# A change to a kernel

A Trainium2 kernel in raw Bass. Each change is traced through the code before it is run; then its result is given, and at the end why.

## The inputs

From the reference program:

~~~python
D_MODEL = 1024
BATCH = 1
SEQ = 256
DEPTH = 1
HEAD_DIM = 128
DSA_HEADS = 4
MOBA_HEADS = 4
IDX_HEADS = 8
IDX_DIM = 64
DSA_TOPK_MAX = 256
MOBA_BLOCK = 256
MOBA_TOPK = 3
D_FF = -(-8 * D_MODEL // 768) * 256
ROPE_THETA = 10000.0
EPS = 1e-6
NEG = -1e30
DSA_Q_BLOCK = 128
MOBA_Q_BLOCK = 32
DSA_W = DSA_HEADS * HEAD_DIM
MOBA_W = MOBA_HEADS * HEAD_DIM
IN_SIZES = (DSA_W, DSA_W, DSA_W, IDX_HEADS * IDX_DIM, IDX_DIM, IDX_HEADS,
            MOBA_W, MOBA_W, MOBA_W, D_MODEL, D_MODEL)
IN_W = sum(IN_SIZES)
N_MOD = 6
DEPTH_2 = 2
N_A_LAYERS = DEPTH_2 // 2
N_B_LAYERS = DEPTH_2 - N_A_LAYERS
D_FF_2 = 2816
CONV_WIDTH = 3
N_HEADS = 16
HEAD_DIM_2 = D_MODEL // N_HEADS
N_KV_GROUPS = 4
HEADS_PER_GROUP = N_HEADS // N_KV_GROUPS
CMP_BLOCK = 32
CMP_STRIDE = 16
CMP_HIDDEN = 4 * HEAD_DIM_2
SEL_BLOCK = 64
N_SELECT = 16
WINDOW = 512
N_BRANCH = 3
N_KV_SLOTS = 6
QUERY_CHUNK = 32
FORCE_SCORE = 1e9
MASK_SCORE = -1e30
_drawn_inputs = setup_inputs
def setup_inputs(seed=0):
    out = dict(first_inputs(seed))
    for name, value in second_inputs(seed + 1).items():
        if name != "x":
            out[name + "_2"] = value
    return out
def setup_inputs(seed=0):
    import zlib
    import numpy as np
    out = dict(_drawn_inputs(seed))
    spreads = {}
    factors = {'g_mix_norm': 3.996,
     'g_ffn_norm': 2.802,
     'g_q_dsa': 8.0,
     'g_k_dsa': 8.0,
     'g_q_moba': 8.0,
     'g_k_moba': 8.0,
     'ffn_norm_2': 4.331,
     'kv_norm_2': 8.0,
     'cmp_pos_2': 3.219,
     'cmp_b1_2': 61.434,
     'k_norm_2': 8.0,
     'q_norm_2': 8.0}
    for name, (base, spread) in spreads.items():
        noise = np.random.default_rng([zlib.crc32(name.encode()), seed]).standard_normal(out[name].shape)
        drawn = base * np.exp(spread * noise) if base else spread * noise
        out[name] = __import__('jax').numpy.asarray(drawn.astype(out[name].dtype))
    for name, factor in factors.items():
        out[name] = (out[name] * factor).astype(out[name].dtype)
    return out
~~~

## The kernel

This version passes the check below. Parts that the changes do not touch are left out, as marked.

~~~python
from contextlib import ExitStack
import numpy as np
import concourse.bass as bass
from concourse import mybir
ALU = mybir.AluOpType
ACT = mybir.ActivationFunctionType
F32 = mybir.dt.float32
F32R = mybir.dt.float32r
AX = mybir.AxisListType
P = 128
T = 256
TT = T // P
D = 1024
KT = D // P
FF = 2816
GC = 256
NJ = FF // GC
UNIT = 2048
RING = 3
EARLY = 6
HD = 128
NH = 4
IH, ID = 8, 64
TOPK = 64
NQ, DH, NG = 16, 64, 4
CB, CS = 32, 16
NC = (T - CB) // CS + 1
EPS = 1e-6
NEG = -1e30
TAKEN = -3e38
HI_SCALE = (IH ** -0.5) * (ID ** -0.5)
C_ID, C_ONE, C_COSH, C_SINH = 0, 128, 256, 512
C_COSI, C_SINI, C_MASK, C_CM, C_CV, C_END = 768, 896, 1024, 1280, 1312, 1344
# ... lines 34 to 53 left out
def make_plan():
    plan, units = [], []
    def add(kind, **a):
        item = dict(a, kind=kind)
        plan.append(item)
        return item
    def lin(stage, chunk, parts, extra=(), before_evac=()):
        for part in range(parts):
            add("lin", stage=stage, chunk=chunk, part=part, parts=parts, unit=len(units))
            units.append((stage, chunk, part))
            for e in extra[part:part + 1]:
                for a in e:
                    plan.extend(a)
        plan.extend(before_evac)
        add("evac", stage=stage, chunk=chunk)
    def tgroup(stage, n, **a):
        return [dict(a, kind="tp", stage=stage, g=g) for g in range(n)]
    def ffn(f, stage, norm, last=False):
        add("ffn", f=f, stage=stage, norm=norm, last=last, unit=len(units))
        for j in range(NJ + 1):
            if j < NJ:
                units.extend([(stage, j, 0), (stage, j, 1)])
            if j > 0:
                units.append((stage + "_d", j - 1, 0))
    def norm(n, plain):
        if plain:
            plan.extend(tgroup("norm", 4, norm=n))
            add("square")
        else:
            add("square")
            add("scale_x", norm=n)
            plan.extend(tgroup("normf", 4, norm=n))
    def attention(items, slots):
        steps = []
        for i in range(len(items) + 2):
            s = []
            if i < len(items):
                s += [dict(items[i], kind="qk"), dict(items[i], kind="sm")]
            if 1 <= i <= len(items):
                s.append(dict(items[i - 1], kind="tp", stage="p", g=0))
            if i >= 2:
                s.append(dict(items[i - 2], kind="pv"))
            steps.append(s)
        return [steps[k * len(steps) // slots:(k + 1) * len(steps) // slots] for k in range(slots)]
    def part(stage, chunk, number, parts, after=(), inside=()):
        subs = len(inside) if inside else 1
        for q in range(subs):
            add("lin", stage=stage, chunk=chunk, part=number, parts=parts, unit=len(units), sub=q, subs=subs)
            if inside:
                plan.extend(inside[q])
        units.append((stage, chunk, number))
        for a in after:
            plan.extend(a)
        add("then split", unit=len(units) - 1)
    def evac(stage, chunk=0):
        return [dict(kind="evac", stage=stage, chunk=chunk)]
    def mod(m, half):
        return [dict(kind="mod", m=m, half=half)]
    def mod_sum(m):
        return [dict(kind="tp", stage="mod", g=m)]
    def topk(tt, piece):
        return [dict(kind="topk", tt=tt, piece=piece)]
    def spread(steps, parts):
        n = 4 * parts
        quarters = [sum(steps[k * len(steps) // n:(k + 1) * len(steps) // n], []) for k in range(n)]
        return [quarters[4 * p_:4 * p_ + 4] for p_ in range(parts)]
    index = [[[dict(kind="ix", tt=tt, pair=pr)] for pr in range(4)] for tt in range(TT)]
    add("init")
    plan.extend(mod(1, 0) + mod(1, 1) + mod(0, 0) + mod(0, 1) + mod_sum(1))
    add("square")
    plan.extend(mod(2, 0) + mod(2, 1))
    add("scale_x", norm=0)
# ... lines 126 to 175 left out
    for j in range(4):
        add("glu", j=j, unit=len(units))
        units.extend([("cv", j, 0), ("cv", j, 1)])
    for c in range(2):
        lin("cb", c, 2)
# ... lines 181 to 192 left out
    for s in range(2):
        add("xp", s=s)
        lin("cm", s, 2)
        plan.append(dict(kind="tp", stage="hc", g=0, c=s))
        add("cmp", s=s)
    plan.append(dict(kind="tp", stage="kc", g=0))
    norm(7, True)
    lin("qg", 0, 2)
# ... lines 201 to 203 left out
    for tt in range(TT):
        add("cs", tt=tt)
        plan.append(dict(kind="tp", stage="pc", g=0, c=tt, tt=tt))
        add("co_", tt=tt)
    att = [dict(b=b, h=h, tt=tt) for h in range(NQ) for tt in range(TT) for b in ("sel", "win")]
# ... lines 209 to 216 left out
    def split(upto):
        nonlocal s
        while s <= upto and s < len(units):
            full.append(dict(kind="split", unit=s))
            s += 1
    for item in plan:
        if item["kind"] == "lin" and item["unit"] == 0:
            split(RING - 1)
        if item["kind"] == "then split":
            split(item["unit"] + RING)
            continue
        full.append(item)
        if item["kind"] == "lin" and "sub" not in item:
            split(item["unit"] + RING)
        if item["kind"] == "glu":
            split(item["unit"] + 1 + RING)
        if item["kind"] == "ffn":
            n = 3 * NJ
            item["have"] = s
            s = min(item["unit"] + n + RING, len(units))
    count = {}
    def number(key, n=1):
        count[key] = count.get(key, 0) + n
        return count[key] - n
    raw = []
    unit_raw, pair_after, pi_of = {}, {}, {}
    last_p = None
    for item in full:
        k = item["kind"]
        item["n"] = number("kind " + k)
        if k == "split":
            unit_raw[item["unit"]] = len(raw)
            raw.append(("unit", item["unit"]))
        if k == "mod":
            item["raw"] = len(raw)
            item["by"] = "pool" if item["m"] >= 4 else "dve" if item["m"] else "pe"
            item["of"] = number("mod by " + item["by"])
            raw.append(("mod", item["m"], item["half"], item["by"], item["of"]))
        if k == "lin" and item["part"] == 0 and item.get("sub", 0) == 0:
            pi_of[item["stage"], item["chunk"]] = item["pi"] = number("pi")
# ... lines 257 to 277 left out
        if k == "ffn":
            item["tg"], item["hl"], item["gi"] = number("tg", NJ), number("hl", NJ), number("gi", NJ)
            for u in range(item["have"], min(item["unit"] + 3 * NJ + RING, len(units))):
                unit_raw[u] = len(raw)
                raw.append(("unit", u))
        if k == "glu":
            item["tg"], item["gi"] = number("tg"), number("gi")
# ... lines 285 to 289 left out
    for item in full:
# ... lines 291 to 306 left out
    freed = [("raw_done", r[1] + 1) if r[0] == "unit" else ("mod_used_" + r[3], r[4] + 1) for r in raw]
    return full, units, raw, unit_raw, find, pair_after, freed
def turn(r):
    return (r - EARLY) // RING + 1
PAIRED = ("norm", "normf", "o", "merged", "on")
def two_block_program(nc, A, out):
    plan, units, raws, unit_raw, find, pair_after, freed = make_plan()
    def rows(w):
        return w.rearrange("(k p) n -> p k n", p=P)
# ... lines 316 to 321 left out
    def unit_source(u):
        stage, c, part = units[u]
        ks = slice(4 * part, 4 * part + 4)
        if stage in in_at:
# ... lines 326 to 346 left out
    with ExitStack() as ctx:
        def sb(name, shape, dt=F32):
            return ctx.enter_context(nc.sbuf_tensor(name, [P, *shape], dt))
        sems = {}
        def sem(name):
            if name not in sems:
                sems[name] = ctx.enter_context(nc.semaphore(name))
            return sems[name]
        raw = sb("raw_ring", [RING, UNIT])
# ... lines 356 to 389 left out
        def carve(*shape):
            n = int(np.prod(shape))
            v = arena[:, used[0]:used[0] + n]
            used[0] += n
            assert used[0] <= arena_size, (used[0], arena_size)
            if len(shape) == 1:
                return v
            names = "abcd"[:len(shape)]
            return v.rearrange(f"p ({' '.join(names)}) -> p {' '.join(names)}",
                               **{k: s for k, s in zip(names[1:], shape[1:])})
# ... lines 400 to 406 left out
        q_t, k_t = carve(NH, T), carve(NH, T)
        early_at.append(used[0])
        v_s = carve(TT, 512)
        qi_t = carve(4, T)
# ... lines 411 to 413 left out
        sig = carve(TT, 2, D)
        early_at.append(used[0])
        gt = carve(2, D)
        b_row = arena[:, 0:D]
        acc = carve(2, 512)
        pq = carve(TT, 512)
        early_at.append(used[0])
        ro = carve(TT, 512)
        score = carve(TT, T)
# ... lines 423 to 467 left out
        bank = [ctx.enter_context(nc.psum_tensor(f"bank{b}", [P, 512], F32)) for b in range(8)]
        def mask_of(item):
            if item["b"] == "dsa":
                return mask_d[:, item["tt"], 0:P * (item["tt"] + 1)]
            return const[:, C_MASK + P * (1 - item["tt"]):C_MASK + 2 * P]
        def wait_group(eng, tg):
            eng.wait_ge(sem(f"t_free{tg % 2}"), tg // 2 + 1)
        def wait_bank(eng, tg):
            if tg >= 2:
                eng.wait_ge(sem(f"t_free{tg % 2}"), tg // 2)
        def wait_pair(eng, pi):
            eng.wait_ge(sem(f"pair_free{pi % 2}"), pair_after[pi])
        def wait_product(eng, stage, chunk):
            eng.wait_ge(sem("unit_used"), find["unit", stage, chunk] + 1)
# ... lines 482 to 484 left out
        def unit_view(ring, u, shape):
            v = ring[:, u % RING, 0:int(np.prod(shape))]
            names = "abc"[:len(shape)]
            return v.rearrange(f"p ({' '.join(names)}) -> p {' '.join(names)}",
                               **{k: s for k, s in zip(names[1:], shape[1:])})
        def unit_size(u):
            return unit_source(u)[1]
        class Tick:
            def __init__(self, eng, name):
                self.eng, self.sem, self.count = eng, sem(name), 0
            def __call__(self, ins):
                ins.then_inc(self.sem, 1)
                self.count += 1
                return self.count
            def wait(self, n=None):
                self.eng.wait_ge(self.sem, self.count if n is None else n)
            def step(self, ins):
                self(ins)
                self.wait()
        def ffn_loop(item):
            return (3, 3 if item["last"] else 4)
# ... lines 506 to 541 left out
        def _(sp):
            def fill(slot, words, src):
                v, full = raw[:, slot, 0:words], sem(f"raw_full{slot}")
                if len(src.shape) == 3:
                    sp.dma_start(v.rearrange("p (k n) -> p k n", k=src.shape[1]), src).then_inc(full, 32)
                    return
                v = v.rearrange("p (k s n) -> p k s n", k=src.shape[1], s=2)
                for half_ in range(2):
                    sp.dma_start(v[:, :, half_, :], src[:, :, half_, :]).then_inc(full, 16)
# ... lines 551 to 554 left out
            for item in plan:
                if item["kind"] == "ffn":
                    first, turns = 3, 3
                    u0 = item["unit"] + 2 + 3 * (first - 1) + RING
                    loops[unit_raw[u0]] = (item, first, turns)
            r = 0
            while r < len(raws):
                if r in loops:
                    item, first, turns = loops[r]
# ... lines 564 to 569 left out
                                sp.wait_ge(sem("raw_done"), raws[rr - RING][1] + 1 + i * 6)
# ... lines 571 to 579 left out
                if r < EARLY:
# ... lines 581 to 583 left out
                    if r == 2:
                        r1 = [A["g_mix_norm"], A["g_ffn_norm"], A["ffn_norm_2"], A["mix_norm_2"], A["kv_norm_2"], A["conv_w_2"], A["cmp_pos_2"]]
                        at = 0
                        for a in r1:
                            n = int(np.prod(a.shape)) // P
                            flat = a if len(a.shape) == 1 else (a.rearrange("a b -> (a b)") if len(a.shape) == 2 else a.rearrange("a b c -> (a b c)"))
                            sp.dma_start(rows1[at:at + n, :], flat.rearrange("(r q) -> r q", q=P)).then_inc(sem("rows_full"), 16)
                            at += n
# ... lines 592 to 608 left out
        def _(pool):
            tick = Tick(pool, "pool_tick")
            def inverse_root(dst, src, width, scale, done):
                tick.step(pool.tensor_scalar(src, src, 1.0 / width, EPS, ALU.mult, ALU.add))
                n = dst.free_size() if callable(dst.free_size) else dst.free_size
                hv = half[0:dst.shape[0], 0:n]
                if len(dst.shape) == 3:
                    hv = hv.rearrange("p (a b) -> p a b", a=dst.shape[1])
                ins = pool.tensor_tensor(dst, src, hv, ALU.pow)
                if scale != 1.0:
                    tick.step(ins)
                    ins = pool.tensor_scalar(dst, dst, scale, None, ALU.mult)
                ins.then_inc(sem(done), 1)
            tick.step(pool.memset(half[:, :], -0.5))
            for item in plan:
                k = item["kind"]
                if k == "mod" and item["by"] == "pool":
                    mod_half(pool, tick, item)
                if k == "square":
                    pool.wait_ge(sem("ss_ready"), item["n"] + 1)
                    inverse_root(rstd[:, :], ss[:, :], D, 1.0, "rstd_ready")
                if k == "evac" and item["stage"] in ("qb", "kb", "qa", "ka"):
                    pool.wait_ge(sem("qss_ready"), item["nq"] + 1)
                    if item["stage"][0] == "q":
                        dst = rq[:, 0 if item["stage"] == "qa" else 1, :, :]
                        inverse_root(dst, qss[:, :, 0:NH], HD, -HD ** -0.5, "qr_ready")
                    else:
                        inverse_root(qr[:, :, 0:NH], qss[:, :, 0:NH], HD, 1.0, "qr_ready")
                if k == "evac" and item["stage"] == "kv" and item["chunk"]:
                    pool.wait_ge(sem("qss_ready"), item["nq"] + 1)
                    inverse_root(qr[:, :, 0:NG], qss[:, :, 0:NG], DH, 1.0, "qr_ready")
                if k == "evac" and item["stage"] == "qg":
                    pool.wait_ge(sem("qss_ready"), item["nq"] + 1)
                    c = item["chunk"]
                    inverse_root(rqn[:, :, 8 * c:8 * c + 8], qss[:, :, :], DH, -DH ** -0.5, "qr_ready")
                if k == "cmp" and item["s"] == 0:
                    pool.wait_ge(sem("qss_ready"), item["nq"] + 1)
                    inverse_root(qr[0:60, 0, 0:1], qss[0:60, 0, 0:1], DH, 1.0, "qr_ready")
                if k == "lin" and item["stage"] == "kv" and item["chunk"] == 0 and item["part"] == 0:
                    pool.wait_ge(sem("x_ready"), 4 * xu[5])
                    pool.dma_start(kgb[:, 0:3, :], A["k_norm_2"].rearrange("(o a) b -> o a b", o=1).to_broadcast([P, 3, DH])).then_inc(sem("small_full"), 16)
                    pool.dma_start(kgb[:, 3, :], A["q_norm_2"].to_broadcast([P, DH])).then_inc(sem("small_full"), 16)
                    pool.dma_start(w2, A["cmp_w2_2"].rearrange("s (k p) d -> p s k d", p=P)).then_inc(sem("small_full"), 16)
                    pool.dma_start(b1r[0:1], A["cmp_b1_2"].rearrange("(o s) n -> o s n", o=1)).then_inc(sem("small_full"), 16)
                    pool.memset(v_bd, 0.0)
                    pool.memset(pc, 0.0)
                    pool.memset(hc_p, 0.0).then_inc(sem("zeros_ready"), 1)
        @block.scalar
        def _(act):
            tick = Tick(act, "act_tick")
            act.dma_start(x[:, :, :], A["x"][0].rearrange("(t p) d -> p t d", p=P)).then_inc(sem("x_full"), 16)
            def split(u, r, gate):
                act.wait_ge(sem(f"raw_full{r % RING}"), 32 * turn(r))
                if gate is not None:
                    act.wait_ge(sem("unit_used"), gate)
                words = unit_size(u)
                act.activation(w_hi[:, u % RING, 0:words], raw[:, r % RING, 0:words], ACT.Copy)\
                   .then_inc(sem("hi_ready"), 1)
            for item in plan:
# ... lines 668 to 675 left out
                if k == "split":
                    u = item["unit"]
                    split(u, unit_raw[u], u - RING + 1 if u >= RING else None)
                if k == "square":
                    n = item["n"]
                    if n == 0:
# ... lines 682 to 829 left out
                    act.wait_ge(sem("sm_done"), it + 1)
                    if it >= 2:
                        act.wait_ge(sem("t_done"), find["tg", "p", it - 2] + 1)
                    act.activation(p_s[:, it % 2, 0:n], s_s[:, it % 2, 0:n], ACT.Exp, scale=-1.0,
                                   bias=mn[:, it:it + 1], accum_out=sm[:, it:it + 1]).then_inc(sem("exp_done"), 1)
                if k == "sigmoid":
                    act.wait_ge(sem("o_ready"), 2 * NH * TT)
                    act.dma_start(b_row[0:1, :], A["b_mod"][0:1, 5 * D:6 * D]).then_inc(sem("b_row_full"), 16)
                    for c_ in range(2):
                        wait_pair(act, find["pi", "gb", c_])
                    for tt in range(TT):
                        for a in range(2):
                            ins = act.activation(sig[:, tt, a, :], sig[:, tt, a, :], ACT.Sigmoid)
                    ins.then_inc(sem("sig_ready"), 1)
                if k == "cs":
                    act.wait_ge(sem("cs_ready"), item["tt"] + 1)
                    act.activation(pc_s, pc_s, ACT.Exp, scale=-1.0).then_inc(sem("cs_exp"), 1)
                if k == "co_":
                    act.wait_ge(sem("cv_done"), item["tt"] + 1)
                    for a in range(2):
                        ins = act.activation(o2[:, item["tt"], 512 * a:512 * a + 512], bank[4 + a][:, :], ACT.Copy)
                    ins.then_inc(sem("oc_ready"), 1)
                if k == "xp":
                    act.wait_ge(sem("xp_full"), item["s"] + 1)
                    act.activation(xp_hi[:, :, :].rearrange("p a b -> p (a b)"), xpf.rearrange("p a b -> p (a b)"),
                                   ACT.Copy).then_inc(sem("xp_hi_ready"), 1)
                if k == "glu":
                    if item["j"] == 0:
                        act.wait_ge(sem("rstd_ready"), 4)
                    act.wait_ge(sem("unit_used"), item["unit"] + 2)
                    for tt in range(TT):
                        act.activation(glu_s[:, tt, :], bank[tt][:, 0:GC], ACT.Copy, scale=rstd[:, tt:tt + 1])\
                           .then_inc(sem("sg_ready"), 1)
                    act.wait_ge(sem("t_done"), item["tg"] + 1)
                    act.activation(v_t[:, 2 * item["j"]:2 * item["j"] + 2, 2:2 + T],
                                   bank[6 + item["tg"] % 2][:, :].rearrange("p (a t) -> p a t", a=2), ACT.Copy)\
                       .then_inc(sem(f"t_free{item['tg'] % 2}"), 1)
                if k == "ffn":
                    f = item["f"]
                    if f:
                        act.wait_ge(sem("rstd_ready"), item["norm"] + 1)
                    def step(jb, i=None):
                        two = lambda a: 0 if i is None else a * 2 * i
                        def next_split(q):
                            u = item["unit"] + (2 + 3 * (jb - 1) if jb else 0) + q + RING
                            if u >= len(units) or u < item["have"]:
                                return
                            split_at(u)
                        def split_at(u):
                            act.wait_ge(sem(f"raw_full{unit_raw[u] % RING}"), 32 * turn(unit_raw[u]) + two(32))
                            act.wait_ge(sem("unit_used"), u - RING + 1 + two(3))
                            act.activation(w_hi[:, u % RING, :], raw[:, unit_raw[u] % RING, :], ACT.Copy)\
                               .then_inc(sem("hi_ready"), 1)
                        qs = [0, 1, 2] if jb else [0, 1]
                        if jb < NJ:
                            next_split(0)
                            act.wait_ge(sem("unit_used"), item["unit"] + 3 * jb + (1 if jb else 2) + two(3))
                            for tt in range(TT):
                                act.activation(glu_s[:, tt, :], bank[tt][:, 0:GC], ACT.Silu,
                                               scale=rstd[:, tt:tt + 1] if f else 1.0).then_inc(sem("sg_ready"), 1)
                            for q in qs[1:]:
                                next_split(q)
                            tg = item["tg"] + jb
                            act.wait_ge(sem("t_done"), tg + 1 + two(1))
                            act.activation(f_hi[:, jb % 2, :, :].rearrange("p a b -> p (a b)"), bank[6 + tg % 2][:, :],
                                           ACT.Copy).then_inc(sem("hi_t"), 1)
                        else:
                            u = item["unit"] + 3 * NJ - 1 + RING
                            if u < len(units):
                                split_at(u)
                    first, turns = ffn_loop(item)
                    for j in range(first):
                        step(j)
                    with act.Fori(0, turns) as i:
                        for h in range(2):
                            step(first + h, i)
                    for j in range(first + 2 * turns, NJ + 1):
                        step(j)
        @block.vector
        def _(dve):
            tick = Tick(dve, "dve_tick")
            updates = [0]
            def lo_split(u, r, two=lambda a: 0):
                dve.wait_ge(sem("hi_ready"), u + 1 + two(3))
                words = unit_size(u)
                dve.tensor_tensor(w_lo[:, u % RING, 0:words], raw[:, r % RING, 0:words],
                                  w_hi[:, u % RING, 0:words].bitcast(F32), ALU.subtract).then_inc(sem("raw_done"), 1)
            def rope(dst, src, cos, sin, heads, w, done=None):
                n = heads * w
                s3 = src.rearrange("p (h w) -> p h w", h=heads)
                a3 = rope_a[:, 0:n].rearrange("p (h w) -> p h w", h=heads)
                b3 = rope_b[:, 0:n].rearrange("p (h w) -> p h w", h=heads)
                def over(t):
                    return t.unsqueeze(1).to_broadcast([P, heads, t.shape[-1]])
                tick(dve.tensor_tensor(a3, s3, over(cos), ALU.mult))
                tick(dve.tensor_tensor(b3[:, :, 0:w // 2], s3[:, :, w // 2:w], over(sin[:, 0:w // 2]), ALU.mult))
                tick.step(dve.tensor_tensor(b3[:, :, w // 2:w], s3[:, :, 0:w // 2], over(sin[:, w // 2:w]), ALU.mult))
                ins = dve.tensor_tensor(dst, rope_a[:, 0:n], rope_b[:, 0:n], ALU.add)
                tick.step(ins) if done is None else ins.then_inc(sem(done), 1)
            def update(tt, nb, src, how):
                xv = x[:, tt, 512 * nb:512 * nb + 512]
                if how == "half":
                    ins = dve.scalar_tensor_tensor(xv, src, 0.5, xv, ALU.mult, ALU.add)
                elif how == "one":
                    ins = dve.tensor_tensor(xv, src, xv, ALU.add)
                else:
                    g = gt[:, how, 512 * nb:512 * nb + 512]
                    tmp = rope_a if updates[0] % 2 else rope_b
                    if updates[0] >= 2:
                        dve.wait_ge(sem("x_ready"), updates[0] - 1)
                    tick.step(dve.tensor_tensor(tmp, src, g, ALU.mult))
                    ins = dve.tensor_tensor(xv, tmp, xv, ALU.add)
                ins.then_inc(sem("x_ready"), 1)
                updates[0] += 1
            for item in plan:
                k = item["kind"]
                if k == "split":
                    lo_split(item["unit"], unit_raw[item["unit"]])
                if k == "mod" and item["by"] == "dve":
                    mod_half(dve, tick, item)
                    if item["m"] == 1 and item["half"] == 1:
                        dve.wait_ge(sem("init_done"), 1)
                        tick(dve.tensor_copy(cols1[:, :], bank[4][:, 0:P]))
                        dve.tensor_copy(cols2[:, :], bank[4][:, P:P + 56]).then_inc(sem("cols_ready"), 1)
                        dve.wait_ge(sem("cols_ready"), 1)
                if k == "mod_a":
                    n = item["norm"]
                    for g in range(6 * n, 6 * n + 4):
                        wait_group(dve, find["tg", "mod", g])
                    dve.scalar_tensor_tensor(mod_s[:, n, :], modc[:, n, 8:16], 1.0, cols1[:, 8 * n:8 * n + 8],
                                             ALU.add, ALU.mult).then_inc(sem("mod_ready"), 1)
                if k == "scale_x":
                    dve.wait_ge(sem("rstd_ready"), item["norm"] + 1)
                    for tt in range(TT):
                        ins = dve.tensor_scalar(o1[:, tt, :], x[:, tt, :], rstd[:, tt:tt + 1], None, ALU.mult)
                        ins.then_inc(sem("xn_ready"), 1)
                if k == "tp":
                    st, tg, g = item["stage"], item["tg"], item["g"]
                    b = bank[6 + tg % 2]
                    free = sem(f"t_free{tg % 2}")
                    if st == "mod":
                        dve.wait_ge(sem("t_done"), tg + 1)
                        which = g // 2
                        if which in (2, 5):
                            dve.tensor_copy(gt[:, which // 3, 512 * (g % 2):512 * (g % 2) + 512], b[:, :]).then_inc(free, 1)
                        else:
                            n, at = (0, which) if which < 2 else (1, which - 3)
                            at = 8 * at + 4 * (g % 2)
                            bc = 8 + 4 * g
                            dve.tensor_tensor(modc[:, n, at:at + 4], b[:, 0:4], cols2[:, bc:bc + 4], ALU.add).then_inc(free, 1)
                    if st in PAIRED:
                        dve.wait_ge(sem("hi_t"), item["hl"] + 1)
                        if st == "norm":
                            col = {2: 16, 3: 48, 4: 24, 5: 64, 6: 32, 7: 56, 8: 40}[item["norm"]]
                            for kk in range(2):
                                c = 2 * g + kk
                                ins = dve.scalar_tensor_tensor(h_lo[:, c, :], b[:, kk * T:(kk + 1) * T], cols1[:, col + c:col + c + 1],
                                                               h_hi[:, c, :].bitcast(F32), ALU.mult, ALU.subtract)
                            ins.then_inc(free, 1)
                        elif st == "normf":
                            hv = h_hi[:, 2 * g:2 * g + 2, :]
                            tick.step(dve.tensor_copy(hv, hf[:, :, T * (g % 2):T * (g % 2) + T]))
                            dve.tensor_tensor(h_lo[:, 2 * g:2 * g + 2, :], hf[:, :, T * (g % 2):T * (g % 2) + T], hv.bitcast(F32), ALU.subtract)\
                               .then_inc(free, 1)
                        else:
                            dve.tensor_tensor(h_lo[:, 2 * g:2 * g + 2, :].rearrange("p a b -> p (a b)"), b[:, :],
                                              h_hi[:, 2 * g:2 * g + 2, :].rearrange("p a b -> p (a b)").bitcast(F32), ALU.subtract)\
                               .then_inc(free, 1)
                    if st == "cb":
                        c0 = 2 * g
                        dve.wait_ge(sem("t_done"), tg + 1)
                        yv = y_t[:, c0:c0 + 2, :].rearrange("p a b -> p (a b)")
                        hv = h_hi[:, c0:c0 + 2, :].rearrange("p a b -> p (a b)")
                        tick.step(dve.tensor_tensor(yv, b[:, :], cv_t[:, c0:c0 + 2, :].rearrange("p a b -> p (a b)"), ALU.mult))
                        tick.step(dve.tensor_copy(hv, yv))
                        dve.tensor_tensor(h_lo[:, c0:c0 + 2, :].rearrange("p a b -> p (a b)"), yv, hv.bitcast(F32), ALU.subtract)\
                           .then_inc(free, 1)
# ... lines 1007 to 1165 left out
                if k == "cs":
# ... lines 1167 to 1192 left out
                    dve.tensor_tensor(pc[:, :, 0:NC], v, small[:, 32:48].unsqueeze(2).to_broadcast([P, NQ, NC]), ALU.mult)\
                       .then_inc(sem("pc_ready"), 1)
                if k == "xp":
                    s_ = item["s"]
                    if s_ == 0:
                        wait_group(dve, find["tg", "kvt", (0, 2)])
                        wait_group(dve, find["tg", "kvt", (0, 3)])
                    else:
                        dve.wait_ge(sem("xp_hi_ready"), 1)
                        wait_product(dve, "cm", 0)
                    pos = cols1[:, 96 + 16 * s_:96 + 16 * s_ + 16]
                    for g in range(NG):
                        xv = x2[:, s_, g, :].rearrange("p (n a) -> p n a", a=CS)
                        for e in range(2):
                            dst = xpf[:, 8 * e:8 * e + 8, NC * g:NC * g + NC].rearrange("p k n -> p n k")
                            ins = dve.tensor_tensor(dst, xv[:, e:e + NC, 0:CS:2],
                                                    pos[:, 8 * e:8 * e + 8].unsqueeze(1).to_broadcast([P, NC, 8]), ALU.add)
                            ins.then_inc(sem("xp_full"), 1) if g == NG - 1 and e else tick(ins)
                    dve.wait_ge(sem("xp_hi_ready"), s_ + 1)
                    dve.tensor_tensor(xp_lo[:, :, :].rearrange("p a b -> p (a b)"), xpf.rearrange("p a b -> p (a b)"),
                                      xp_hi[:, :, :].rearrange("p a b -> p (a b)").bitcast(F32), ALU.subtract)\
                       .then_inc(sem("xp_ready"), 1)
                if k == "cmp":
                    dve.wait_ge(sem("cmp_done"), item["s"] + 1)
                    if item["s"] == 0:
                        kcv = bank[4][0:60, 0:DH]
                        tick.step(dve.tensor_copy(kc[0:60, 0, :], kcv))
                        tick.step(dve.tensor_tensor(kc[0:60, 1, :], kc[0:60, 0, :], kc[0:60, 0, :], ALU.mult))
                        dve.tensor_reduce(qss[0:60, 0, 0:1], kc[0:60, 1, :], AX.X, ALU.add).then_inc(sem("qss_ready"), 1)
                        dve.wait_ge(sem("qr_ready"), item["nq"] + 1)
                        tick.step(dve.scalar_tensor_tensor(kc[0:60, 0, :], kc[0:60, 0, :], qr[0:60, 0, 0:1], kg[0:60, 0, :], ALU.mult, ALU.mult))
                        dve.tensor_copy(kc[0:60, 1, :], kc[0:60, 0, :]).then_inc(sem("kc_ready"), 1)
                    else:
                        dve.wait_ge(sem("zeros_ready"), 1)
                        for hh in range(4):
                            rows_ = slice(32 * hh, 32 * hh + 32)
                            ins = dve.tensor_copy(v_bd[rows_, :, DH * hh:DH * hh + DH],
                                                  bank[5][rows_, 0:256].rearrange("p (g d) -> p g d", g=NG))
                            tick(ins) if hh < 3 else ins.then_inc(sem("v_bd_ready"), 1)
                if k == "glu":
                    gi = item["gi"]
                    if item["j"] == 0:
                        dve.memset(v_t[:, :, 0:2], 0.0).then_inc(sem("v_t_ready"), 1)
                    for tt in range(TT):
                        dve.wait_ge(sem("sg_ready"), 2 * gi + tt + 1)
                        dve.scalar_tensor_tensor(glu_a[:, tt, :], bank[tt][:, GC:2 * GC], rstd[:, tt:tt + 1], glu_s[:, tt, :],
                                                 ALU.mult, ALU.mult).then_inc(sem("act_ready"), 1)
                if k == "ffn":
                    f = item["f"]
                    def step(jb, i=None):
                        two = lambda a: 0 if i is None else a * 2 * i
                        def next_lo(q):
                            u = item["unit"] + (2 + 3 * (jb - 1) if jb else 0) + q + RING
                            if u >= len(units) or u < item["have"]:
                                return
                            lo_split(u, unit_raw[u], two)
                        if jb < NJ:
                            next_lo(0)
                            for tt in range(TT):
                                dve.wait_ge(sem("sg_ready"), 2 * (item["gi"] + jb) + tt + 1 + two(2))
                                dve.scalar_tensor_tensor(glu_a[:, tt, :], bank[tt][:, GC:2 * GC], rstd[:, tt:tt + 1] if f else 1.0,
                                                         glu_s[:, tt, :], ALU.mult, ALU.mult).then_inc(sem("act_ready"), 1)
                            for q in ([1, 2] if jb else [1]):
                                next_lo(q)
                            tg = item["tg"] + jb
                            dve.wait_ge(sem("hi_t"), item["hl"] + jb + 1 + two(1))
                            dve.tensor_tensor(f_lo[:, jb % 2, :, :].rearrange("p a b -> p (a b)"), bank[6 + tg % 2][:, :],
                                              f_hi[:, jb % 2, :, :].rearrange("p a b -> p (a b)").bitcast(F32), ALU.subtract)\
                               .then_inc(sem(f"t_free{tg % 2}"), 1)
                        else:
                            u = item["unit"] + 3 * NJ - 1 + RING
                            if u < len(units):
                                lo_split(u, unit_raw[u])
                            for nb in range(2):
                                for tt in range(TT):
                                    if 2 * nb + tt < 3:
                                        dve.wait_ge(sem("d_done"), 3 * f + 2 * nb + tt + 1)
                                    else:
                                        dve.wait_ge(sem("unit_used"), item["unit"] + 3 * NJ)
                                    update(tt, nb, bank[2 + 2 * tt + nb][:, :], "half" if f else 1)
                    first, turns = ffn_loop(item)
                    for j in range(first):
                        step(j)
                    with dve.Fori(0, turns) as i:
                        for h in range(2):
                            step(first + h, i)
                    for j in range(first + 2 * turns, NJ + 1):
                        step(j)
        @block.tensor
        def _(pe):
            def free_pairs(item):
                for q, n in enumerate(item["pairs_before"]):
                    if n:
                        pe.wait_ge(sem(f"pair_free{q}"), n)
            def three(dst, hi, lo, whi, wlo, start, stop):
                pe.matmul(dst, hi, whi, start=start, stop=False)
                pe.matmul(dst, hi, wlo, start=False, stop=False)
                return pe.matmul(dst, lo, whi, start=False, stop=stop)
            def glu_unit(u, half_, need=None, two=lambda a: 0):
                pe.wait_ge(sem("raw_done"), u + 1 + two(3))
                for kk in range(4):
                    kt = 4 * half_ + kk
                    if need is not None and kt % 2 == 0:
                        wait_group(pe, need[str(kt)])
                    wv = [r_[:, u % RING, 512 * kk:512 * kk + 512] for r_ in (w_hi, w_lo)]
                    for tt in range(TT):
                        ins = three(bank[tt][:, :], h_hi[:, kt, tt * P:(tt + 1) * P], h_lo[:, kt, tt * P:(tt + 1) * P],
                                    wv[0], wv[1], kt == 0, kt == KT - 1)
                return ins
            def glu_transposes(tg, gi, two=lambda a: 0, one=0):
                if tg >= 2:
                    pe.wait_ge(sem(f"t_free{tg % 2}"), tg // 2 + one)
                for tt in range(TT):
                    pe.wait_ge(sem("act_ready"), 2 * gi + tt + 1 + two(2))
                    for kk in range(2):
                        ins = pe.transpose(bank[6 + tg % 2][:, kk * T + tt * P:kk * T + (tt + 1) * P],
                                           glu_a[:, tt, kk * P:(kk + 1) * P], ident)
                ins.then_inc(sem("t_done"), 1)
            for item in plan:
                k = item["kind"]
                if k == "init":
                    pe.wait_ge(sem("const_full"), 16)
                    pe.wait_ge(sem("c_full"), 16 * 2)
                    pe.transpose(bank[5][:, 0:KT], rows2[0:KT, :], ident[0:KT, 0:KT]).then_inc(sem("c_t_done"), 1)
                    pe.transpose(bank[4][:, P:P + 56], rows2[0:56, :], ident[0:56, 0:56])
                    pe.wait_ge(sem("rows_full"), 16 * 7)
                    pe.transpose(bank[4][:, 0:P], rows1[:, :], ident).then_inc(sem("init_done"), 1)
                if k == "lin":
                    st, c, part, u, pi = item["stage"], item["chunk"], item["part"], item["unit"], item["pi"]
                    sub, subs = item.get("sub", 0), item.get("subs", 1)
                    pe.wait_ge(sem("raw_done"), u + 1)
                    b = [bank[2 * (pi % 2) + tt] for tt in range(TT)]
                    if part == 0 and sub == 0:
                        if item["pair_before"]:
                            pe.wait_ge(sem(f"pair_free{pi % 2}"), item["pair_before"])
                    if st == "cm":
                        pe.wait_ge(sem("xp_ready"), c + 1)
                        if part == 0:
                            pe.wait_ge(sem("small_full"), 16 * 4)
                            pe.matmul(b[0][0:60, 0:256], ones[0:1, 0:60], b1r[0:1, c, :], start=True, stop=False)
                        for kk in range(8):
                            kt = 8 * part + kk
                            wv = [r_[:, u % RING, 256 * kk:256 * kk + 256] for r_ in (w_hi, w_lo)]
                            ins = three(b[0][0:60, 0:256], xp_hi[:, kt, :], xp_lo[:, kt, :], wv[0], wv[1], False, kt == 15)
                        ins.then_inc(sem("unit_used"), 1)
                        continue
                    n = {"ki": 72, "gn": 48}.get(st, 512)
                    k0 = {"ba": 0, "bb": 4}.get(st, 4 * part)
                    kts = range(KT) if n < 512 else range(k0, k0 + 4)
                    single = st in ("ki", "gn", "ba", "bb")
                    for q, kt in enumerate(kts):
                        if q * subs // len(kts) != sub:
                            continue
                        if kt % 2 == 0:
                            wait_group(pe, item["need"][str(kt)])
                        wv = [r_[:, u % RING, n * q:n * q + n] for r_ in (w_hi, w_lo)]
                        for tt in range(TT):
                            first_ = q == 0 and (single or part == 0)
                            last_ = q == len(kts) - 1 and (single or part == 1)
                            ins = three(b[tt][:, 0:n], h_hi[:, kt, tt * P:(tt + 1) * P], h_lo[:, kt, tt * P:(tt + 1) * P],
                                        wv[0], wv[1], first_, last_)
# ... lines 1354 to 1539 left out
                if k == "ffn":
                    f = item["f"]
                    def step(jb, i=None):
                        two = lambda a: 0 if i is None else a * 2 * i
                        u = item["unit"] + (2 + 3 * (jb - 1) if jb else 0)
                        if jb < NJ:
                            need = item["need"] if jb == 0 else None
                            glu_unit(u, 0, need, two).then_inc(sem("unit_used"), 1)
                            glu_unit(u + 1, 1, need, two).then_inc(sem("unit_used"), 1)
                            u += 2
                        if jb > 0:
                            tg = item["tg"] + jb - 1
                            pe.wait_ge(sem("raw_done"), u + 1 + two(3))
                            pe.wait_ge(sem(f"t_free{tg % 2}"), tg // 2 + 1 + (0 if i is None else i))
                            fb = (jb - 1) % 2
                            order = [(nb, tt) for nb in range(2) for tt in range(TT)] if jb == NJ else \
                                    [(nb, tt) for tt in range(TT) for nb in range(2)]
                            if jb == NJ:
                                for n_, (nb, tt) in enumerate(order):
                                    for kk in range(2):
                                        ins = three(bank[2 + 2 * tt + nb][:, :], f_hi[:, fb, kk, tt * P:(tt + 1) * P], f_lo[:, fb, kk, tt * P:(tt + 1) * P],
                                                    w_hi[:, u % RING, D * kk + 512 * nb:D * kk + 512 * nb + 512],
                                                    w_lo[:, u % RING, D * kk + 512 * nb:D * kk + 512 * nb + 512], False, kk == 1)
                                    ins.then_inc(sem("d_done" if n_ < 3 else "unit_used"), 1)
                            else:
                                for kk in range(2):
                                    for nb, tt in order:
                                        ins = three(bank[2 + 2 * tt + nb][:, :], f_hi[:, fb, kk, tt * P:(tt + 1) * P], f_lo[:, fb, kk, tt * P:(tt + 1) * P],
                                                    w_hi[:, u % RING, D * kk + 512 * nb:D * kk + 512 * nb + 512],
                                                    w_lo[:, u % RING, D * kk + 512 * nb:D * kk + 512 * nb + 512], jb == 1 and kk == 0, False)
                                ins.then_inc(sem("unit_used"), 1)
                        if jb < NJ:
                            glu_transposes(item["tg"] + jb, item["gi"] + jb, two, 0 if i is None else i)
                    free_pairs(item)
                    first, turns = ffn_loop(item)
                    for j in range(first):
                        step(j)
                    with pe.Fori(0, turns) as i:
                        for h in range(2):
                            step(first + h, i)
                    for j in range(first + 2 * turns, NJ + 1):
                        step(j)
_INS = ["x", "c", "w_mod", "b_mod", "g_mix_norm", "g_ffn_norm", "w_in", "g_q_dsa", "g_k_dsa", "g_q_moba", "g_k_moba",
# ... lines 1583 to 1585 left out
def kernel(**inputs):
# ... lines 1587 to 1592 left out
    for name in _INS:
        a = _np.ascontiguousarray(inputs[name])
        arrays[f"in_{name}_dram"] = a
        args[name] = nc.dram_tensor(f"in_{name}_dram", a.shape, _mybir.dt.from_np(a.dtype), kind="ExternalInput").ap()
    arrays["const_dram"] = constant_table()
    args["const"] = nc.dram_tensor("const_dram", (P, C_END), F32, kind="ExternalInput").ap()
    out = nc.dram_tensor("out_0_dram", (T, D), F32, kind="ExternalOutput").ap()
# ... lines 1600 to 1603 left out
~~~

## The check

Each version is built for the chip and then run in the instruction-level simulator with its race detector on. The run must end, and the outputs must be finite and agree with the reference within bounds. A version can fail by a data race, a semaphore race, a deadlock, NaN or inf, wrong values, a read of memory that it has not written, or a refusal by the build. The simulator fills memory that was never written with NaN and refuses most reads of bytes that still belong to an earlier tile.

## Change 1, to the kernel above

~~~diff
--- before.py
+++ after.py
@@ -887,12 +887,16 @@
                             for tt in range(TT):
                                 act.activation(glu_s[:, tt, :], bank[tt][:, 0:GC], ACT.Silu,
                                                scale=rstd[:, tt:tt + 1] if f else 1.0).then_inc(sem("sg_ready"), 1)
-                            for q in qs[1:]:
-                                next_split(q)
+                            if jb < NJ - 1:
+                                for q in qs[1:]:
+                                    next_split(q)
                             tg = item["tg"] + jb
                             act.wait_ge(sem("t_done"), tg + 1 + two(1))
                             act.activation(f_hi[:, jb % 2, :, :].rearrange("p a b -> p (a b)"), bank[6 + tg % 2][:, :],
                                            ACT.Copy).then_inc(sem("hi_t"), 1)
+                            if jb == NJ - 1:
+                                for q in qs[1:]:
+                                    next_split(q)
                         else:
                             u = item["unit"] + 3 * NJ - 1 + RING
                             if u < len(units):
@@ -908,7 +912,7 @@
         @block.vector
         def _(dve):
             tick = Tick(dve, "dve_tick")
-            updates = [0]
+            updates, after_norm = [0], []
             def lo_split(u, r, two=lambda a: 0):
                 dve.wait_ge(sem("hi_ready"), u + 1 + two(3))
                 words = unit_size(u)
@@ -943,6 +947,9 @@
                 updates[0] += 1
             for item in plan:
                 k = item["kind"]
+                if k == "square" and after_norm:
+                    u = after_norm.pop()
+                    lo_split(u, unit_raw[u])
                 if k == "split":
                     lo_split(item["unit"], unit_raw[item["unit"]])
                 if k == "mod" and item["by"] == "dve":
@@ -1252,17 +1259,18 @@
                                 dve.wait_ge(sem("sg_ready"), 2 * (item["gi"] + jb) + tt + 1 + two(2))
                                 dve.scalar_tensor_tensor(glu_a[:, tt, :], bank[tt][:, GC:2 * GC], rstd[:, tt:tt + 1] if f else 1.0,
                                                          glu_s[:, tt, :], ALU.mult, ALU.mult).then_inc(sem("act_ready"), 1)
-                            for q in ([1, 2] if jb else [1]):
-                                next_lo(q)
+                            if jb < NJ - 1:
+                                for q in ([1, 2] if jb else [1]):
+                                    next_lo(q)
                             tg = item["tg"] + jb
                             dve.wait_ge(sem("hi_t"), item["hl"] + jb + 1 + two(1))
                             dve.tensor_tensor(f_lo[:, jb % 2, :, :].rearrange("p a b -> p (a b)"), bank[6 + tg % 2][:, :],
                                               f_hi[:, jb % 2, :, :].rearrange("p a b -> p (a b)").bitcast(F32), ALU.subtract)\
                                .then_inc(sem(f"t_free{tg % 2}"), 1)
+                            if jb == NJ - 1:
+                                for q in (1, 2):
+                                    next_lo(q)
                         else:
-                            u = item["unit"] + 3 * NJ - 1 + RING
-                            if u < len(units):
-                                lo_split(u, unit_raw[u])
                             for nb in range(2):
                                 for tt in range(TT):
                                     if 2 * nb + tt < 3:
@@ -1278,6 +1286,9 @@
                             step(first + h, i)
                     for j in range(first + 2 * turns, NJ + 1):
                         step(j)
+                    u = item["unit"] + 3 * NJ - 1 + RING
+                    if u < len(units):
+                        after_norm.append(u)
         @block.tensor
         def _(pe):
             def free_pairs(item):
~~~

### Trace

1. The diff, hunk by hunk.
 - ACT ffn `step`: at `jb == NJ - 1` the `next_split(q)` for q = 1, 2 moves behind the `f_hi` copy (w_hi, raw, `hi_ready`, `hi_t`).
 - DVE: `updates, after_norm = [0], []`, a Python list.
 - DVE plan loop: at a `square` item with a pending unit, `lo_split(u, unit_raw[u])` is issued (raw, w_hi, w_lo, `hi_ready`, `raw_done`).
 - DVE ffn `step`: at `jb == NJ - 1` the `next_lo` calls move behind `f_lo`. At `jb == NJ` the `lo_split` of unit+3*NJ-1+RING is removed.
 - DVE after the ffn loop: that unit is appended to `after_norm`.

2. When is `jb == NJ - 1` true? NJ = 11. `ffn_loop` returns (3, 4) for a non-last ffn: static 0, 1, 2, a loop whose traced jb is 3 or 4, then static 11. Value 10 is never a traced jb, so both moved branches are absent and the loop bodies are unchanged. For the last ffn (3, 3) gives static 9, 10, 11. At jb = 10, u = unit+2+27+q+3 = unit+32+q. A last ffn has len(units) = unit+33, so q = 1, 2 return at `if u >= len(units)`. The moves change nothing there either.

3. The updates now start earlier on DVE. Could `update` read a bank that PE still writes? The PE order at jb = 11 is (nb,tt) = (0,0), (0,1), (1,0), (1,1), banks 2, 4, 3, 5, each of the first three with `d_done`. DVE waits `3 * f + 2 * nb + tt + 1` in the same order, then `unit_used` at unit+33. Each read is of a bank that PE has left, so no collision arises.

4. Let U be a non-last ffn's first unit. Its last three splits are U+33, U+34, U+35, and s becomes U+36. ACT still does `split_at(U+35)` at jb = 11, behind `unit_used` >= U+33. DVE leaves with `raw_done` = U+35, where each count n is supposed to mean that units 0..n-1 are split. U+35 waits for the next `square`. The question is whether another `lo_split` or a consumer of U+35 comes before that square.

5. For ffn 0, if a plain norm follows directly, the items are four `norm` transposes, then `square`. The transposes do not wait on `raw_done`, and `lo_split(U+35)` comes before anything later. The same holds wherever `norm(...)` follows directly. Lines 126 to 192 are mostly left out, so those places are not settled by print, but one later place is.

6. Which ffns exist? The `col` table gives norms 2, 4, 6, 8 the columns 16, 24, 32, 40. By the `rows1` order (`g_mix_norm` 8 rows, `g_ffn_norm` 8, then `ffn_norm_2`) these are the four ffn norms of the second block. The `square` waits and `rstd_ready` >= norm+1 number the squares in order. `rstd` is one buffer, so the ffn of norm 6 must precede the square of norm 7, and its x update must precede norm 7's transposes. The printed plan has, without a gap: `for s in range(2): add("xp", s=s)`, `lin("cm", s, 2)`, hc, `cmp`, then kc, then `norm(7, True)`. So the ffn of norm 6 stands before the `xp` loop. The next square after it is the one inside `norm(7, True)`; `xp`, `lin`, `evac`, `tp` and `cmp` are not `square`.

7. Hand run, with that ffn directly before `xp` (if other lins stood between, they would only bring the same thing earlier). U+33, U+34 are cm chunk 0; U+35, U+36 cm chunk 1; U+37, U+38 qg chunk 0. `lin` without "sub" is followed by `split(item["unit"] + RING)`:
 - after lin U+33: DVE `lo_split(U+36)`, `raw_done` U+35 -> U+36.
 - after lin U+34: `lo_split(U+37)`, -> U+37.
 - lin U+35: PE waits `raw_done` >= U+36, met by the split of U+36.
 - after it `lo_split(U+38)`, -> U+38; after lin U+36 `lo_split(U+39)`, -> U+39.
 - at norm 7's square: `lo_split(U+35)`, -> U+40.
 The count is one short throughout and its increments name the wrong unit.

8. What does PE read at lin U+35? `w_lo[:, (U+35) % RING]` was last written for U+32, the ffn's final down unit. Its `w_hi` is right, its `w_lo` is stale. The bytes are written, so this is no unwritten read. It gives finite products with a wrong low part. Whether that alone exceeds the bounds depends on magnitudes; a low part is a small remainder.

9. What does the late `lo_split(U+35)` touch? Slot (U+35) % 3 is now U+38's: `w_hi` and `w_lo` there hold qg chunk 0 part 1. Its only wait is `hi_ready` >= U+36, long met. It writes `w_lo` in that slot. The PE reader of that slot, lin qg part 1, waits `raw_done` >= U+39. That value was reached at `lo_split(U+39)`, before the late split. Could the `need` groups order it? They wait on `t_free` from the norm tp items, which DVE issues before the `square` item, so they do not cover the late write either. The `pair_before` wait concerns product banks released earlier. PE's read of `w_lo` and DVE's write of it are therefore unordered.

10. The raw side is the same. For an unbroken ring of units, SP refills the raw slot of U+38 with U+41 once `raw_done` >= U+39 (`freed` is `raw_done`, r[1] + 1). That is also reached before the late split, which reads exactly that raw slot. A DMA write and a DVE read then overlap with nothing between. The Trainium skill's overview calls unsynced concurrent access to one memory a real hazard, as engines run in parallel unless a semaphore stands between them.

11. Does anything hang? Waits on `raw_done` in this stretch are met: PE at U+36 needs U+37, given by `lo_split(U+37)`; PE at U+37 needs U+38, given by `lo_split(U+38)`. ACT's split of U+38 needs `unit_used` >= U+36, given after lin U+35. The late split restores the count to U+40, so no cycle forms. `raw_done` has only DVE as incrementer, in order, so it is no semaphore race by itself.

12. Weighing. The moved branches are void. The deferred split is harmless where a square follows directly, but after the norm 6 ffn the cm units come in between. The result is a stale `w_lo` for U+35, then unordered accesses of `w_lo` and raw at norm 7's square. The unordered pairs follow on every schedule because no wait covers them, and the race detector reports during the run, before the outputs are compared. The forecast is a data race, with wrong values as the runner-up.

Verdict before the run: it fails with a data race (chance of passing: 6 in 100).

### Result

The version failed with a data race.

~~~text
RaceCondition: Single-core race (core 0)
READ(raw_ring) without proper synchronization with prior op WRITE(raw_ring) that updates raw_full1 to 2272, but this READ only waited on raw_full1 >= 2240. The prior op is SDMA packets on HWDGE queue of SP (qSPDynamicHW) engines 0,1,2,3,4,5,6,7,8,9,10,11,12,13,14,15 (#323 on engine 0).
Prior Instruction I-764 :  SP DMACopy wait:S[raw_done]>=191 out=[dt.float32@raw_ring_set+2048:[[6144, 128], [512, 4], [1, 512]]] in=[dt.float32@in_nsa_w_qg_2_dram_set+549376:[[1072, 128], [137216, 4], [1, 512]]] queue=qSPDynamicHW mode=Copy oob_is_err=True cce_op=AluOpType.bypass single_packet=False ant_dge_precooked=True  update:S[raw_full1]+=32
Current Instruction I-4016 : DVE TensorTensor wait:S[hi_ready]>=188 out=[dt.float32r@w_lo_ring_set+2048:[[6144, 128], [1, 2048]]] in=[dt.float32@raw_ring_set+2048:[[6144, 128], [1, 2048]], dt.float32@w_hi_ring_set+2048:[[6144, 128], [1, 2048]]] op=AluOpType.subtract  update:S[raw_done]++1
~~~

## Trying a fix

Step 10 found this: I-4016 is the late `lo_split(U+35)`, unit 187 by `hi_ready` >= 188; I-764 refills its raw slot behind `raw_done` >= 191, that is U+39. A repair must split U+35 before any later unit, keeping the delay past the updates.

~~~diff
--- before.py
+++ after.py
@@ -948,5 +948,5 @@
             for item in plan:
                 k = item["kind"]
-                if k == "square" and after_norm:
+                if k in ("square", "split") and after_norm:
                     u = after_norm.pop()
                     lo_split(u, unit_raw[u])
~~~

After the norm 6 ffn the pending unit now goes out at the first `split` item, before `lo_split(U+36)`, so `raw_done` counts units in order again and both the raw refill and the PE read of `w_lo` are covered. The risk is a deadlock: lin U+33 and U+34 need only U+34 and U+35, already counted, and `xp` needs no `raw_done`. Left-out plan lines leave a small doubt. Chance of passing: 92 in 100.

The patched version passed the check.

The pass bears out the cause: by the code, at the first `split` item after the norm 6 ffn, unit U+35 is now split ahead of U+36. The patched version was not run on a chip. The patch cures the fault and still keeps the split behind the updates. In the printed plan it gives up only the longer delay to `square` after the norm 6 ffn; left-out lines may hold other such places. `next_lo` in the ffn `step` does not test `after_norm`, so it relies on a `square` or `split` item before the next ffn; left-out lines hide some of those places.

## Why change 1 failed

The rule that decides comes from the code: a count n on `raw_done` must mean that units 0 to n-1 are split, because PE and SP wait on the count and cannot name a unit. Before the change the `jb == NJ` branch kept this rule: DVE issued that `lo_split` before the updates, hence before any later plan item.

A chip can be harmed, since no wait orders the DMA write that refills the raw slot against the DVE read. The size of the numerical error was not measured.

The trace in hindsight. Steps 6 to 10 decided it, and step 10 names the reported pair. The recount agrees: U = 152, 187 % 3 = 1, and U+38 = 190 shares that slot. The DMA source offset 549376 = 512 * 1072 + 512 is `qg` chunk 1, part 1, likely the refill for unit 193 = U+41.

Steps 6, 7 and 10 leaned on left-out lines for the plan order and the SP refill; the message settles the refill's wait. The stale `w_lo` (step 8) and the `w_lo` overwrite (step 9) are not reported. By the code the patched version has neither, because 187 is split before 188, which follows the first `cm` linear, and before the linear that reads 187.

To carry over. When a step that increments a shared counting semaphore is deferred, check at every place where it can be pending that no later step raises the count in its stead, if a waiter reads the count as "all units up to n". A consumer on another engine may stand earlier in the plan: it is only held until the count is reached, provided that the deferred step does not itself wait, directly or through others, for that consumer.
